# A change to a kernel

A Trainium2 kernel in raw Bass. Each change is traced through the code before it is run; then its result is given, and at the end why.

## The inputs

From the reference program:

~~~python
D_MODEL = 1024
BATCH = 1
SEQ = 128
DEPTH = 1
DEC_BATCH = 1
DEC_SEQ = 1024
PAST_LEN = 256
GRID_W = 64
GLA_HEADS = 4
GLA_DV = (D_MODEL // 2) // GLA_HEADS
GLA_DK = GLA_DV // 2
GLA_GATE_RANK = 16
GLA_GATE_NORM = 16.0
GLA_CHUNK = 64
HEAD_DIM = 64
ATT_HEADS = (D_MODEL // 2) // HEAD_DIM
KV_HEADS = ATT_HEADS // 4
Q_BLOCK = 128
ROPE_THETA = 10000.0
ROPE_AXIS_PAIRS = HEAD_DIM // 4
N_EXPERTS = 32
TOP_K = 4
EXPERT_FF = D_MODEL
SWIGLU_LIMIT = 7.0
SWIGLU_ALPHA = 1.702
RMS_EPS = 1e-6
SPLIT_SIZES = (GLA_HEADS * GLA_DK, GLA_HEADS * GLA_DK, GLA_HEADS * GLA_DV, GLA_HEADS * GLA_DV,
               GLA_GATE_RANK, GLA_GATE_RANK,
               ATT_HEADS * HEAD_DIM, KV_HEADS * HEAD_DIM, KV_HEADS * HEAD_DIM)
D_IN = sum(SPLIT_SIZES)
D_MIX = GLA_HEADS * GLA_DV + ATT_HEADS * HEAD_DIM
kernel_name = "hybrid_gla_gqa_moe_diffusion_step"
~~~

The reference program's inputs, by name, type and shape:

~~~text
x_prompt: float32 [1, 128, 1024]
x_sample: float32 [1, 1024, 1024]
c: float32 [1, 1024]
cache_k: float32 [1, 1, 256, 2, 64]
cache_v: float32 [1, 1, 256, 2, 64]
state_gla_fwd: float32 [1, 1, 4, 64, 128]
state_gla_bwd: float32 [1, 1, 4, 64, 128]
c_ctx: float32 [1024]
w_ada: float32 [1, 1024, 6144]
b_ada: float32 [1, 6144]
norm_mix: float32 [1, 1024]
w_in: float32 [1, 1024, 2336]
w_gate_f: float32 [1, 16, 256]
b_gate_f: float32 [1, 256]
w_gate_b: float32 [1, 16, 256]
b_gate_b: float32 [1, 256]
gla_norm: float32 [1, 128]
q_norm: float32 [1, 64]
k_norm: float32 [1, 64]
w_out: float32 [1, 1024, 1024]
norm_ffn: float32 [1, 1024]
w_router: float32 [1, 1024, 32]
b_router: float32 [1, 32]
w_gu: float32 [1, 32, 1024, 2048]
b_gu: float32 [1, 32, 2048]
w_down: float32 [1, 32, 1024, 1024]
b_down: float32 [1, 32, 1024]
final_norm: float32 [1024]
~~~

## The kernel

This version passes the check below. Parts that the changes do not touch are left out, as marked.

~~~python
import concourse.bass as bass
from concourse import mybir
from contextlib import ExitStack, contextmanager
P = 128
class Chain:
    def __init__(self, eng, sem):
        self.eng, self.sem, self.base, self.n = eng, sem, 0, 0
    def start(self, base=0):
        self.base, self.n = base, 0
    def link(self, ins):
        ins.then_inc(self.sem, 1)
        self.n += 1
        self.eng.wait_ge(self.sem, self.base + self.n)
def trunk_kernel(nc, t_in, t_out):
    F32, I32, U32 = mybir.dt.float32, mybir.dt.int32, mybir.dt.uint32
    ALU, ACT, AX = mybir.AluOpType, mybir.ActivationFunctionType, mybir.AxisListType
    ds = bass.ds
    DM = t_in["x_sample"].shape[2]
    KT = DM // P
    NS = t_in["x_sample"].shape[1] // P
    NT = NS + 1
    TOK = NT * P
    DIN = t_in["w_in"].shape[2]
    HD = t_in["q_norm"].shape[1]
    NH, GH, DV = 8, 4, P
    NKV = t_in["cache_k"].shape[3]
    NC = t_in["cache_k"].shape[2] // P
# ... lines 28 to 30 left out
    FF = t_in["w_down"].shape[2]
    EPS = 1e-6
    H = 512
    KEYS = (NS + NC) * P
# ... lines 35 to 43 left out
    BF = mybir.dt.bfloat16
# ... lines 45 to 58 left out
    def spread(row, n=P):
        return row.rearrange("(o n) -> o n", o=1).broadcast_to([n, row.shape[0]])
    ctx = ExitStack()
    with ctx:
        W = 53200
        AR = ctx.enter_context(nc.sbuf_tensor("arena", [P, W], F32))
        PS = ctx.enter_context(nc.psum_tensor("psum", [P, 8 * H], F32))
        sems = {}
        def sem(name):
            if name not in sems:
                sems[name] = nc.alloc_semaphore(name=name)
            return sems[name]
# ... lines 71 to 83 left out
        def ar(at, n, rows=P, r0=0):
            assert at + n <= W
            return AR[r0:r0 + rows, at:at + n]
        def r3(ap, a):
            return ap.rearrange("p (a b) -> p a b", a=a)
        qkT = r3(ar(0, 4 * TOK), 4)
        v_all = r3(ar(4608, NT * H), NT)
        ga_all = r3(ar(9216, NT * H), NT)
        qaT = r3(ar(13824, 4 * TOK), 4)
        kaT = ar(18432, TOK + NC * P)
        va = r3(ar(19840, (NT + NC) * P), NT + NC)
# ... lines 95 to 114 left out
        def sm(n, rows=P):
# ... lines 116 to 118 left out
        to = [52736]
        def kept(n, rows=P):
            to[0] += n
            return ar(to[0] - n, n, rows)
        ident = kept(P)
# ... lines 124 to 134 left out
        D = ar(22400, 4 * TOK).rearrange("p (d q t) -> p d q t", d=2, q=2)
        RING_B = [r3(ar(27008 + 4096 * i, 4096), KT) for i in range(3)]
        ab = [ar(41088 + TOK * i, TOK) for i in range(2)]
        lg = [ar(43392 + TOK * i, TOK) for i in range(2)]
        pre = ar(45696, TOK)
        keep = ar(46848, TOK)
# ... lines 141 to 147 left out
        S = r3(ar(36224, H), 4)
        St = r3(ar(36736, H), 4)
        seen = ar(37248, H).bitcast(I32)
        Sb = ar(27008, NT * 2 * H).rearrange("p (g u h c) -> p g u h c", g=NT, u=4, h=2)
        eq = ar(41088, H)
        ekc = ar(41600, H)
        qf = ar(42112, H)
        kfc = ar(42624, H)
# ... lines 156 to 170 stand in the diff
        h2T = ar(46592, DM)
        junkE = ar(47616, H).bitcast(mybir.dt.bfloat16)
        w_rt = r3(ar(48128, KT * NE), KT)
        zeros = ar(49984, DM)
        h2s = ar(6144, DM).bitcast(BF)
        spares = r3(ar(51072, TOPK * NE), TOPK)
        raw = [ar(at, 2048) for at in [13824 + 2048 * i for i in range(6)] + [5632 + 2048 * i for i in range(4)] + [50688]]
# ... lines 178 to 185 left out
        ys = [ar(DM * i, DM) for i in range(2)]
        xf = [ar(2 * DM + DM * i, DM) for i in range(2)]
        mG = [ar(4 * DM, DM), ar(5 * DM, DM)]
        fn = ar(6 * DM, DM)
        yf = [ar(7 * DM + DM * i, DM) for i in range(2)]
# ... lines 191 to 197 left out
        mx, nmx, rs, rrs = sm(8), sm(8), sm(8), sm(8)
# ... lines 199 to 211 left out
        def bank(b, n=H, off=0):
            return PS[:, b * H + off:b * H + off + n]
        def bc(ap, n):
            p_, a_ = ap.shape
            return ap.unsqueeze(2).broadcast_to([p_, a_, n])
        def wait(eng, sem_, value):
            eng.wait_ge(sem_, value)
            if not isinstance(value, int):
                eng.wait_ge(sem("ident_in"), 16)
        def settle(eng, steps):
            eng.sem_inc(sem(steps), 1)
        with stage("const_set norms_in pads_out modc_in modl_in w_in_in x_in0 x_in1 rope_in1") as block:
            @block.sync
            def _(sp):
                sp.dma_start(crow[0:KT, :], t_in["c"][0].rearrange("(j p) -> j p", p=P)).then_inc(sem("cond_in"), 16)
                sp.dma_start(crow[KT:2 * KT, :], t_in["c_ctx"].rearrange("(j p) -> j p", p=P)).then_inc(sem("cond_in"), 16)
                sp.dma_start(ident, t_in["ident"]).then_inc(sem("ident_in"), 16)
# ... lines 229 to 242 left out
            def _(act):
# ... lines 244 to 248 left out
                act.dma_start(nw[:, 0:HD], spread(t_in["q_norm"][0])).then_inc(sem("norms_in"), 16)
                act.dma_start(nw[:, HD:2 * HD], spread(t_in["k_norm"][0])).then_inc(sem("norms_in"), 16)
# ... lines 251 to 257 left out
                nc.scalar.activation(sgc, bank(7, 2 * KT), ACT.Sigmoid).then_inc(sem("cond_sig"), 1)
# ... lines 259 to 266 left out
            def _(pool):
# ... lines 268 to 274 left out
                nc.gpsimd.tensor_copy(identb, ident).then_inc(sem("const_set"), 1)
                pool.wait_ge(sem("braw_in"), 32)
                for i in range(3):
# ... lines 278 to 282 left out
                    if i < 2:
                        pool.wait_ge(sem("bias_part"), i + 1)
                        nc.gpsimd.tensor_tensor(braw, braw, bparts[i], ALU.subtract).then_inc(sem("bias_rest"), 1)
            @block.vector
            def _(dve):
                dve.wait_ge(sem("cond_sig"), 1)
                nc.vector.tensor_tensor(scT, bank(7, 2 * KT), sgc, ALU.mult).then_inc(sem("scT_ready"), 1)
                dve.wait_ge(sem("brow_in"), 32)
                own = Chain(dve, sem("own_a0"))
                for n in range(4):
                    piece = mrow[:, n * H:(n + 1) * H]
                    dve.wait_ge(sem("ada1_made"), n + 1)
                    add = nc.vector.tensor_tensor(piece, bank(n)[0:2, :], brow[:, n * H:(n + 1) * H], ALU.add)
                    if n < 2:
                        add.then_inc(sem("mod1_ready"), 1)
                    else:
                        own.link(add)
                        nc.vector.scalar_tensor_tensor(piece, piece, 1.0, nrow[:, (n - 2) * H:(n - 1) * H],
                                                       ALU.add, ALU.mult).then_inc(sem("mod1_ready"), 1)
            @block.tensor
            def _(pe):
                pe.wait_ge(sem("cond_in"), 32)
                pe.wait_ge(sem("ident_in"), 16)
                nc.tensor.transpose(bank(7, 2 * KT), crow, ident[0:2 * KT, 0:2 * KT]).then_inc(sem("condT_made"), 1)
# ... lines 307 to 494 left out
        with stage("pads_out state_in vecs_ready seen_in") as block:
# ... lines 496 to 546 left out
            def _(dve):
# ... lines 548 to 576 left out
                def ada(n):
                    to = mrow2[n % 2]
# ... lines 579 to 582 left out
                    add = nc.vector.tensor_tensor(to, bank(6 + n % 2)[0:2, :], brow2[n % 2], ALU.add)
                    if n in (4, 5):
                        own.link(add)
                        dve.wait_ge(sem("nrow2_in"), 32)
                        add = nc.vector.scalar_tensor_tensor(to, to, 1.0, nrow2[n % 2], ALU.add, ALU.mult)
# ... lines 588 to 617 left out
        with stage("pads_out seen_in") as block:
# ... lines 619 to 644 left out
            def _(pool):
# ... lines 646 to 649 left out
                with pool.Fori(0, NS) as i:
                    wait(pool, sem("stepped"), i)
                    for d, g in enumerate((i + 1, NS - i)):
                        for half in range(2):
                            rows = slice(64 * half, 64 * half + 64)
# ... lines 655 to 660 left out
            def _(dve):
                own = Chain(dve, sem("own_b2"))
                dve.wait_ge(sem("vecs_ready"), 1)
                def decay_keys(g):
                    wait(dve, sem("ek_made"), g + 1)
                    wait(dve, sem("kf_transposed"), g)
                    nc.vector.tensor_tensor(r4(kf), kT_tile(g), r4(ek), ALU.mult).then_inc(sem("kf_made"), 1)
                def keep_sums(g):
                    wait(dve, sem("sums_made"), g + 1)
                    for half in range(2):
                        rows = slice(64 * half, 64 * half + 64)
# ... lines 672 to 696 left out
            def _(pe):
                def turn(g):
                    wait(pe, sem("kf_made"), g + 1)
                    wait(pe, sem("kTM_made"), g)
                    for u in range(4):
                        last = nc.tensor.transpose(bank(0, P, u * P), kf[:, u * P:(u + 1) * P], ident)
                    last.then_inc(sem("kf_transposed"), 1)
                def add(g):
# ... lines 705 to 717 left out
        with stage("pads_out") as block:
            @block.scalar
            def _(act):
                def grow(g):
                    wait(act, sem("qk_decayed"), g)
                    nc.scalar.activation(r4(eq), D_tile(g), ACT.Exp, scale=1.0 / 16).then_inc(sem("eq_made"), 1)
                    nc.scalar.activation(r4(ekc), D_tile(g), ACT.Exp, scale=-1.0 / 16).then_inc(sem("ekc_made"), 1)
# ... lines 725 to 743 left out
            def _(dve):
                own = Chain(dve, sem("own_c"))
                dve.wait_ge(sem("sc_cleared"), 2)
                dve.wait_ge(sem("seen_in"), 16)
                def decay(g):
# ... lines 749 to 753 left out
                    nc.vector.tensor_tensor(r4(kfc), kT_tile(g), r4(ekc), ALU.mult).then_inc(sem("qk_decayed"), 1)
# ... lines 755 to 759 left out
                def gated(g):
                    own.start(g)
                    wait(dve, sem("o_squared"), g + 1)
                    nc.vector.tensor_reduce(so4, r3(osq, GH), AX.X, ALU.add).then_inc(sem("osq_read"), 1)
                    wait(dve, sem("osq_read"), g + 1)
                    nc.vector.tensor_scalar(vo4, so4, 1.0 / DV, EPS, ALU.mult, ALU.add).then_inc(sem("o_mean"), 1)
# ... lines 766 to 770 left out
                    nc.vector.tensor_tensor(gg, on, gg, ALU.mult).then_inc(sem("gla_done"), 1)
# ... lines 772 to 779 left out
            def _(pe):
                def score(g):
                    wait(pe, sem("qk_decayed"), g + 1)
                    wait(pe, sem("gla_masked"), g * 2)
                    for half in range(2):
                        rows = slice(64 * half, 64 * half + 64)
                        for u in range(4):
                            last = nc.tensor.matmul(bank(half, P, u * P), kfc[rows, u * P:(u + 1) * P], qf[rows, u * P:(u + 1) * P],
                                                    start=True, stop=True)
                    last.then_inc(sem("gla_scored"), 1)
                def mix(g):
                    wait(pe, sem("gla_done"), g)
                    wait(pe, sem("gla_masked"), g * 2 + 2)
                    for q in range(2):
                        out = bank(2 + q, 2 * P)
                        for d in range(2):
                            u = 2 * d + q
                            nc.tensor.matmul(out, qf[:, u * P:(u + 1) * P],
                                             Sb[:, ds(g, 1), u, :, :].rearrange("p o h c -> p (o h c)"), start=(d == 0), stop=False)
                        for half in range(2):
                            h = 2 * q + half
                            for d in range(2):
                                u = 2 * d + q
                                last = nc.tensor.matmul(bank(2 + q, P, half * P), sc[half][:, u * P:(u + 1) * P],
                                                        v_all[:, ds(g, 1), h * DV:(h + 1) * DV].rearrange("p o c -> p (o c)"),
                                                        start=False, stop=(half == 1 and d == 1))
                    last.then_inc(sem("gla_made"), 1)
                score(0)
                with pe.Fori(0, NT - 1) as g:
                    mix(g)
                    score(g + 1)
# ... lines 811 to 818 stand in the diff
                for a in range(NC):
                    sp.dma_start(kc[:, a, :], t_in["cache_k"][0, 0, a * P:(a + 1) * P].rearrange("s h d -> s (h d)")).then_inc(sem("cache_in"), 16)
                    sp.dma_start(va[:, NT + a, :], t_in["cache_v"][0, 0, a * P:(a + 1) * P].rearrange("s h d -> s (h d)")).then_inc(sem("cache_in"), 16)
# ... lines 822 to 955 stand in the diff
            j0 = c % 4 * 2
            if c < 8:
                lo = c // 4 * FF
                return w_gu_v[ds(e, 1), :, j0:j0 + 2, lo:lo + FF].rearrange("o p j n -> (o p) j n")
            return w_dn_v[ds(e, 1), :, j0:j0 + 2, :].rearrange("o p j n -> (o p) j n")
        def slot_of(c):
            return c if c < RAW_SLOTS else 7
        def raw_chunk(c):
            return r3(raw[slot_of(c)], 2)
        with stage(" ".join(f"w_in{c}" for c in range(EARLY))) as block:
            @block.sync
            def _(sp):
# ... lines 968 to 976 left out
                with sp.Fori(1, NT) as g:
# ... lines 978 to 982 left out
            def _(act):
                for c in range(EARLY):
                    act.dma_start(raw_chunk(c), chunk_src(0, c)).then_inc(sem(f"w_in{c}"), 16)
                act.wait_ge(sem("zeroed"), 1)
                for a in range(NT + 1):
                    act.dma_start(moe_d[a * P:(a + 1) * P, :], zeros).then_inc(sem("zeros_out"), 16)
                act.dma_start(h2_d[2 * TOK:2 * (TOK + PADS), :].rearrange("(p h) c -> p (h c)", h=2),
                              zeros.bitcast(BF)).then_inc(sem("zeros_out"), 16)
# ... lines 991 to 997 stand in the diff
                def h2_hi(g):
                    wait(act, sem("h2_made"), g + 1)
                    wait(act, sem("h2_out"), g * 16)
                    nc.scalar.activation(h2s.rearrange("p (h q c) -> p h q c", h=2, q=2)[:, :, 0, :],
                                         h2.rearrange("p (h c) -> p h c", h=2), ACT.Copy).then_inc(sem("h2_hi_made"), 1)
                def turned_h2(b):
                    wait(act, sem("h2_transposed"), b + 1)
                    wait(act, sem("routed"), b)
                    nc.scalar.activation(h2T, PS[:, 4 * H:6 * H], ACT.Copy).then_inc(sem("h2T_made"), 1)
                def gates_exp(b):
                    wait(act, sem("top_made"), b + 1)
                    nc.scalar.activation(exg, top8[:, 0:TOPK], ACT.Exp, bias=ntop, accum_out=gsum).then_inc(sem("gates_exp"), 1)
# ... lines 1010 to 1013 left out
                nc.scalar.activation(h2s.rearrange("p (h q c) -> p h q c", h=2, q=2)[:, :, 0, :],
                                     h2.rearrange("p (h c) -> p h c", h=2), ACT.Copy).then_inc(sem("h2_hi_made"), 1)
                with act.Fori(1, NT) as g:
# ... lines 1017 to 1020 left out
                    h2_hi(g)
                turned_h2(NT - 1)
                gates_exp(NT - 1)
            @block.gpsimd
            def _(pool):
                nc.gpsimd.memset(zeros, 0.0).then_inc(sem("zeroed"), 1)
# ... lines 1027 to 1034 stand in the diff
                def scatter(b):
                    wait(pool, sem("entries_made"), b + 1)
                    settle(pool, "pool_steps")
                    for k in range(TOPK):
                        pool.indirect_dma_start(out=list_d, out_offset=bass.IndirectOffsetOnAxis(ap=sloti[:, k:k + 1].bitcast(U32), axis=0),
                                                in_=ent[:, 4 * k:4 * k + 4], in_offset=None).then_inc(sem("listed_out"), 16)
# ... lines 1041 to 1043 left out
                with pool.Fori(1, NT - 1) as g:
# ... lines 1045 to 1048 left out
                pool.sem_inc(sem("mix_staged"), 1)
# ... lines 1050 to 1054 left out
            def _(dve):
                own = Chain(dve, sem("own_e"))
                FRONT_LINKS, BACK_LINKS = 1, 12
                def front(g, latent):
                    gate = mE[0 if latent else 1][0]
                    wait(dve, sem("projected"), g + 1)
                    wait(dve, sem("x1_out"), g * 16)
                    nc.vector.tensor_tensor(x1, PS[:, 0:DM], gate, ALU.mult).then_inc(sem("mix_gated"), 1)
                    wait(dve, sem("mix_gated"), g + 1)
                    wait(dve, sem("xr_in"), g * 16 + 16)
                    nc.vector.tensor_tensor(x1, x1, xr, ALU.add).then_inc(sem("x1_made"), 1)
                def norm(g, latent):
                    _, scale, shift = mE[0 if latent else 1]
                    wait(dve, sem("x1_squared"), g + 1)
                    nc.vector.tensor_scalar(msq, ss, 1.0 / DM, EPS, ALU.mult, ALU.add).then_inc(sem("x1_mean"), 1)
# ... lines 1070 to 1073 left out
                    nc.vector.tensor_tensor(h2, h2, shift, ALU.add).then_inc(sem("h2_made"), 1)
                    wait(dve, sem("h2_hi_made"), g + 1)
                    parts_of = h2s.rearrange("p (h q c) -> p h q c", h=2, q=2)
                    nc.vector.tensor_tensor(parts_of[:, :, 1, :], h2.rearrange("p (h c) -> p h c", h=2), parts_of[:, :, 0, :],
                                            ALU.subtract).then_inc(sem("h2_split"), 1)
                def pick(b):
# ... lines 1080 to 1085 left out
                    nc.vector.tensor_scalar(ntop, top8[:, 0:1], -1.0, None, ALU.mult).then_inc(sem("top_made"), 1)
                    own.link(nc.vector.tensor_copy(idxf, top8i))
                    own.link(nc.vector.tensor_scalar(picked, expert, idxf[:, 0:1], None, ALU.is_equal))
                    for k in range(1, TOPK):
                        ins = nc.vector.scalar_tensor_tensor(picked, expert, idxf[:, k:k + 1], picked, ALU.is_equal, ALU.add)
                        if k < TOPK - 1:
                            own.link(ins)
                    ins.then_inc(sem("picked_made"), 1)
                def enter(b):
# ... lines 1095 to 1104 left out
                    for k in range(TOPK):
                        ins = nc.vector.scalar_tensor_tensor(spares[:, k], expert, idxf[:, k:k + 1], place, ALU.is_equal, ALU.mult,
                                                             accum_out=slotf[:, k:k + 1])
# ... lines 1108 to 1112 left out
                with dve.Fori(1, NT) as g:
# ... lines 1114 to 1123 left out
                own.link(nc.vector.tensor_scalar(cnti, bank(6, NE), float(UNIT - 1), None, ALU.add))
                own.link(nc.vector.tensor_scalar(cnti, cnti, 6, None, ALU.arith_shift_right))
                own.link(nc.vector.tensor_scalar(ntl, cnti, 1.0, None, ALU.max))
                own.link(nc.vector.memset(tstart[:, 0:1], 0))
                own.link(nc.vector.tensor_tensor_scan(tstartf, ones[:, 0:NE], ntl, 0.0, ALU.mult, ALU.add))
                nc.vector.tensor_copy(tstart[:, 1:NE + 1], tstartf).then_inc(sem("tiles_known"), 1)
                nc.vector.tensor_scalar(tlast, tstartf, -1.0, None, ALU.add).then_inc(sem("tiles_known"), 1)
# ... lines 1131 to 1147 stand in the diff
                                                start=(j == 0), stop=(j == KT - 1))
                    if a == 1:
                        last.then_inc(sem("projected"), 1)
                def turn_h2(b):
                    wait(pe, sem("h2_made"), b + 1)
                    wait(pe, sem("h2T_made"), b)
                    for j in range(KT):
                        last = nc.tensor.transpose(PS[:, 4 * H + j * P:4 * H + (j + 1) * P], h2[:, j * P:(j + 1) * P], ident)
                    last.then_inc(sem("h2_transposed"), 1)
                def route(b):
                    wait(pe, sem("h2T_made"), b + 1)
                    wait(pe, sem("top_made"), b)
                    for j in range(KT):
                        last = nc.tensor.matmul(bank(6, NE), h2T[:, j * P:(j + 1) * P], w_rt[:, j, :], start=(j == 0), stop=(j == KT - 1))
# ... lines 1162 to 1218 left out
        B_GATE, B_UP, B_Y, B_ACT, B_X = range(5)
        with stage("") as block:
# ... lines 1221 to 1237 left out
            def _(pool):
# ... lines 1239 to 1242 left out
                nc.gpsimd.tensor_copy(slots, padid.broadcast_to([P, DELAY + 1])).then_inc(sem("held_made"), 1)
                pool.sem_inc(sem("x_turned"), 1)
# ... lines 1245 to 1250 left out
                def shift(j, fresh):
# ... lines 1252 to 1258 left out
                    else:
                        pool.sem_inc(sem("taken"), 1)
                    nc.gpsimd.tensor_copy(held[:, 2:2 * DELAY + 2], moved).then_inc(sem("taken"), 1)
                def add_up(j):
# ... lines 1263 to 1265 left out
                    pool.indirect_dma_start(out=moe_halves,
                                            out_offset=bass.IndirectOffsetOnAxis(ap=held.bitcast(U32)[:, 2 * DELAY:2 * DELAY + 1], axis=0),
                                            in_=yo, in_offset=None, compute_op=ALU.add).then_inc(sem("added_up"), 16)
# ... lines 1269 to 1293 left out
            def _(act):
                def bias_in(e, lo, hi_, name):
                    act.dma_start(brows[0:3, lo:hi_], bias_d[ds(e, 1), :, lo:hi_].rearrange("o r n -> (o r) n")).then_inc(sem(name), 16)
# ... lines 1297 to 1378 left out
            def _(dve):
# ... lines 1380 to 1382 left out
                def lo(e, c):
# ... lines 1384 to 1427 left out
            def _(pe):
                def turn_x(j):
                    wait(pe, sem("gathered"), j * 16 + 16)
                    to = bank(B_X).bitcast(BF)
# ... lines 1432 to 1439 left out
                def bias(b, lo):
# ... lines 1441 to 1485 left out
        with stage("") as block:
# ... lines 1487 to 1503 left out
            def _(act):
                def body(g, slot, n):
# ... lines 1506 to 1508 left out
                    to = t_out["y_prompt"][0] if n is None else t_out["y_sample"][0, ds(g * P - P, P), :]
# ... lines 1510 to 1539 left out
def constants(NS, NT, NE, LISTW, HD, grid_w=64, theta=10000.0):
    import numpy as np
    out = {"ident": np.eye(P, dtype=np.float32)}
    col, row = np.arange(P)[None, :], np.arange(P)[:, None]
# ... lines 1544 to 1566 left out
def kernel(**inputs):
# ... lines 1568 to 1573 left out
    t_in, t_out, given = {}, {}, {}
    for n, a in arrays.items():
        given[f"in_{n}"] = a
        t_in[n] = nc.dram_tensor(f"in_{n}", a.shape, mybir.dt.from_np(a.dtype), kind="ExternalInput").ap()
    for n, shape in _OUTS:
        t_out[n] = nc.dram_tensor(f"out_{n}", shape, mybir.dt.float32, kind="ExternalOutput").ap()
# ... lines 1580 to 1582 left out
~~~

## The check

Each version is built for the chip and then run in the instruction-level simulator with its race detector on. The run must end, and the outputs must be finite and agree with the reference within bounds. A version can fail by a data race, a semaphore race, a deadlock, NaN or inf, wrong values, a read of memory that it has not written, or a refusal by the build. The simulator fills memory that was never written with NaN and refuses most reads of bytes that still belong to an earlier tile.

## Change 1, to the kernel above

~~~diff
--- before.py
+++ after.py
@@ -156,15 +156,17 @@
         sc = [ar(43136 + H * i, H) for i in range(2)]
         osq = ar(44160, H)
         on = ar(44672, H)
-        oatt = r3(ar(36224, NT * H), NT)
+        oattT = r3(ar(36224, 4 * TOK), 4)
         qst = ar(45184, H)
-        pr = [ar(45696 + KEYS * i, KEYS) for i in range(2)]
-        pT = [ar(48256 + KEYS * i, KEYS) for i in range(2)]
+        pr = [ar(45696 + 2 * KEYS * i, 2 * KEYS) for i in range(2)]
+        pT = [ar(at, 2 * KEYS) for at in (22400, 6144)]
+        share = ar(24960, H)
+        mx3, c_sum, c_share = ar(25472, 3), ar(25475, NH), ar(25483, NH)
         kc = r3(ar(50816, NC * P), NC)
         w_out = r3(ar(27008, KT * DM), KT)
         mE = [[ar(3 * DM * c + DM * i, DM) for i in range(3)] for c in range(2)]
         xr = ar(41472, DM)
-        mixs = ar(42496, DM)
+        mixs = ar(42496, H)
         x1 = ar(43520, DM)
         h2 = ar(44544, DM)
         mixT = ar(45568, DM)
@@ -811,8 +813,23 @@
                 mix(NT - 1)
         SCALE = float(HD) ** -0.5
         RG = NH // NKV
-        AHEAD = 2
-        head = lambda hh: (hh // RG, hh % RG)
+        PAIRS = NS * RG
+        BLOCKS = NS + NC
+        T_BANKS, O_BANK = (5, 6), 7
+        heads_rows = lambda v: slice(HD * v, HD * v + HD)
+        def cycles(eng, cycle):
+            for r in range(1, RG):
+                cycle(0, r)
+            with eng.Fori(1, NS) as t:
+                for r in range(RG):
+                    cycle(t, r)
+            cycle(NS, 0)
+            cycle(NS, 1)
+        scores_on = lambda t: not isinstance(t, int) or t < NS
+        mixes_on = lambda t, r: not isinstance(t, int) or t * RG + r >= 2
+        turns_on = lambda t, r: not isinstance(t, int) or t * RG + r <= PAIRS
+        closes = lambda t, r, at: r == at and not (isinstance(t, int) and t == 0)
+        t_bank = lambda m, i: T_BANKS[(m + i) % 2]
         with stage("pads_out mE_in w_out_in") as block:
             @block.sync
             def _(sp):
@@ -822,134 +839,201 @@
                 for c in range(2):
                     for i, r in enumerate((2, 4, 3)):
                         sp.dma_start(mE[c][i], spread(mod_d[c, r])).then_inc(sem("mE_in"), 16)
-                for j in range(KT):
+                for j in range(KT // 2):
                     sp.dma_start(w_out[:, j, :], w_out_v[:, j, :]).then_inc(sem("w_out_in"), 16)
+                for v in range(NKV):
+                    rows = t_in["w_out"][0, H + v * RG * HD:H + (v + 1) * RG * HD, :].rearrange("(r d) n -> d r n", d=HD)
+                    sp.dma_start(w_out[heads_rows(v), KT // 2:KT, :], rows).then_inc(sem("w_out_in"), 16)
             @block.gpsimd
             def _(pool):
                 def q_slices(g, n):
                     for r in range(RG):
                         if n is not None:
-                            wait(pool, sem("scored"), n + RG + r + 1)
+                            wait(pool, sem("scored"), n * 3 + r * 3 + 3)
                         nc.gpsimd.tensor_copy(qst[:, r * P:(r + 1) * P], qaT[:, r, ds(g * P, P)]).then_inc(sem("q_staged"), 1)
                 q_slices(1, None)
                 with pool.Fori(2, NT) as g:
-                    q_slices(g, g * NH - 2 * NH)
-                for r in range(AHEAD):
-                    pool.wait_ge(sem("scored"), (NS - 1) * NH + RG + r + 1)
-                    pool.sem_inc(sem("q_staged"), 1)
+                    q_slices(g, g * RG - 2 * RG)
             @block.scalar
             def _(act):
+                def exps(n, r):
+                    for v in range(NKV):
+                        at = v * RG + r
+                        wait(act, sem("max_made"), n * 2 + v + 1)
+                        nc.scalar.activation(pr[r % 2][:, v * KEYS:(v + 1) * KEYS], PS[:, v * KEYS:(v + 1) * KEYS], ACT.Exp,
+                                             bias=nmx[:, at:at + 1], scale=SCALE, accum_out=rs[:, at:at + 1]).then_inc(sem("exp_made"), 1)
                 act.wait_ge(sem("kcT_made"), 1)
-                nc.scalar.activation(kaT[:, TOK:TOK + NC * P], bank(7, NC * P), ACT.Copy).then_inc(sem("kcT_kept"), 1)
+                nc.scalar.activation(kaT[:, TOK:TOK + NC * P], bank(O_BANK, NC * P), ACT.Copy).then_inc(sem("kcT_kept"), 1)
                 act.wait_ge(sem("c_shifted"), 1)
-                nc.scalar.activation(pr[0][:, 0:NH * P], pr[0][:, 0:NH * P], ACT.Exp, scale=SCALE).then_inc(sem("c_exp"), 1)
+                nc.scalar.activation(pr[1][:, 0:NH * P], pr[1][:, 0:NH * P], ACT.Exp, scale=SCALE).then_inc(sem("c_exp"), 1)
                 act.wait_ge(sem("c_transposed"), 1)
-                nc.scalar.activation(pT[0][:, 0:NH * P], PS[:, 2 * H:4 * H], ACT.Copy).then_inc(sem("c_pT"), 1)
-                act.wait_ge(sem("max_made"), 1)
-                nc.scalar.activation(pr[0], PS[:, 0:KEYS], ACT.Exp, bias=nmx[:, 0:1], scale=SCALE,
-                                     accum_out=rs[:, 0:1]).then_inc(sem("exp_made"), 1)
-                with act.Fori(0, NS) as t:
-                    for hh in range(NH):
-                        n = t * NH + hh
-                        nx = (hh + 1) % NH
-                        wait(act, sem("p_transposed"), n * 3 + 1)
-                        nc.scalar.activation(pT[hh % 2][:, 0:H], bank(6), ACT.Copy).then_inc(sem("pT_first"), 1)
-                        wait(act, sem("max_made"), n + 2)
-                        nc.scalar.activation(pr[nx % 2], PS[:, (nx % 2) * 3 * H:(nx % 2) * 3 * H + KEYS], ACT.Exp,
-                                             bias=nmx[:, nx:nx + 1], scale=SCALE, accum_out=rs[:, nx:nx + 1]).then_inc(sem("exp_made"), 1)
+                nc.scalar.activation(pT[1][:, 0:NH * P], PS[:, T_BANKS[0] * H:(T_BANKS[0] + 2) * H], ACT.Copy).then_inc(sem("c_pT"), 1)
+                exps(0, 0)
+                act.wait_ge(sem("shares_spread"), 1)
+                nc.scalar.activation(share, bank(T_BANKS[0]), ACT.Copy).then_inc(sem("share_kept"), 1)
+                def cycle(t, r):
+                    n = t * RG + r
+                    m, p = n - 1, (r - 1) % 2
+                    if turns_on(t, r):
+                        for i in range(2):
+                            wait(act, sem("p_turned"), m * 5 + i + 1)
+                            nc.scalar.activation(pT[p][:, i * KEYS:i * KEYS + H], bank(t_bank(r - 1, i)), ACT.Copy).then_inc(sem("pT_act"), 1)
+                    if scores_on(t):
+                        exps(n, r)
+                    if closes(t, r, 0):
+                        wait(act, sem("shares_spread"), t + 1)
+                        wait(act, sem("norm_done"), t)
+                        nc.scalar.activation(share, bank(T_BANKS[0]), ACT.Copy).then_inc(sem("share_kept"), 1)
+                cycles(act, cycle)
             @block.vector
             def _(dve):
                 own = Chain(dve, sem("own_d"))
+                c_scores = r3(PS[:, T_BANKS[0] * H:(T_BANKS[0] + 2) * H], NH)
+                c_weights = r3(pr[1][:, 0:NH * P], NH)
                 dve.wait_ge(sem("c_scored"), 1)
-                own.link(nc.vector.tensor_reduce(mx, r3(PS[:, 0:NH * P], NH), AX.X, ALU.max))
-                nc.vector.tensor_tensor(r3(pr[0][:, 0:NH * P], NH), r3(PS[:, 0:NH * P], NH), bc(mx, P), ALU.subtract).then_inc(sem("c_shifted"), 1)
+                own.link(nc.vector.tensor_reduce(mx, c_scores, AX.X, ALU.max))
+                nc.vector.tensor_tensor(c_weights, c_scores, bc(mx, P), ALU.subtract).then_inc(sem("c_shifted"), 1)
+                own_l = Chain(dve, sem("own_dl"))
+                def peaks(n, r):
+                    own_l.start(n * 3)
+                    for a in range(3):
+                        wait(dve, sem("scored"), n * 3 + a + 1)
+                        last = nc.vector.tensor_reduce(mx3[:, a:a + 1], PS[:, a * H:min((a + 1) * H, KEYS)], AX.X, ALU.max)
+                    own_l.link(last)
+                    own_l.link(nc.vector.tensor_reduce(mx[:, r:r + 1], mx3, AX.X, ALU.max))
+                    nc.vector.tensor_scalar(nmx[:, r:r + 1], mx[:, r:r + 1], -SCALE, None, ALU.mult).then_inc(sem("max_made"), 1)
+                    own_l.link(nc.vector.tensor_reduce(mx[:, RG + r:RG + r + 1], PS[:, KEYS:2 * KEYS], AX.X, ALU.max))
+                    nc.vector.tensor_scalar(nmx[:, RG + r:RG + r + 1], mx[:, RG + r:RG + r + 1], -SCALE, None, ALU.mult).then_inc(sem("max_made"), 1)
+                def close(g, mixed):
+                    wait(dve, sem("mixed"), mixed)
+                    wait(dve, sem("share_kept"), g + 1)
+                    nc.vector.tensor_tensor(oattT[:, :, ds(g * P, P)], r3(bank(O_BANK), RG), r3(share, RG), ALU.mult).then_inc(sem("norm_done"), 1)
                 dve.wait_ge(sem("c_exp"), 1)
-                own.link(nc.vector.tensor_reduce(rs, r3(pr[0][:, 0:NH * P], NH), AX.X, ALU.add))
-                own.link(nc.vector.reciprocal(rrs, rs))
+                own.link(nc.vector.tensor_reduce(c_sum, c_weights, AX.X, ALU.add))
+                nc.vector.reciprocal(c_share, c_sum).then_inc(sem("c_shares"), 1)
+                peaks(0, 0)
                 dve.wait_ge(sem("c_mixed"), 1)
-                nc.vector.tensor_tensor(r3(oatt[:, 0, :], NH), r3(bank(4), NH), bc(rrs, HD), ALU.mult).then_inc(sem("c_done"), 1)
-                own_l = Chain(dve, sem("own_dl"))
-                def top(n, hh):
-                    wait(dve, sem("scored"), n + 1)
-                    own_l.link(nc.vector.tensor_reduce(mx[:, hh:hh + 1], PS[:, (hh % 2) * 3 * H:(hh % 2) * 3 * H + KEYS], AX.X, ALU.max))
-                    nc.vector.tensor_scalar(nmx[:, hh:hh + 1], mx[:, hh:hh + 1], -SCALE, None, ALU.mult).then_inc(sem("max_made"), 1)
-                top(0, 0)
-                with dve.Fori(0, NS) as t:
-                    own_l.start(t * 2 * NH + 1)
-                    def finish(n, hh):
-                        wait(dve, sem("mixed"), n + 1)
-                        own_l.link(nc.vector.reciprocal(rrs[:, hh:hh + 1], rs[:, hh:hh + 1]))
-                        nc.vector.tensor_scalar(oatt[:, ds(t + 1, 1), hh * HD:(hh + 1) * HD], bank(7, HD, hh % RG * P + head(hh)[0] * HD).unsqueeze(1),
-                                                rrs[:, hh:hh + 1], None, ALU.mult).then_inc(sem("head_done"), 1)
-                    for hh in range(NH):
-                        n = t * NH + hh
-                        top(n + 1, (hh + 1) % NH)
-                        if hh >= 1:
-                            finish(n - 1, hh - 1)
-                        wait(dve, sem("p_transposed"), n * 3 + 2)
-                        nc.vector.tensor_copy(pT[hh % 2][:, H:2 * H], bank(6)).then_inc(sem("pT_rest"), 1)
-                        wait(dve, sem("p_transposed"), n * 3 + 3)
-                        nc.vector.tensor_copy(pT[hh % 2][:, 2 * H:KEYS], bank(6, 2 * P)).then_inc(sem("pT_rest"), 1)
-                    finish(n, NH - 1)
+                dve.wait_ge(sem("share_kept"), 1)
+                nc.vector.tensor_tensor(oattT[:, :, 0:P], r3(bank(O_BANK), RG), r3(share, RG), ALU.mult).then_inc(sem("norm_done"), 1)
+                def cycle(t, r):
+                    n = t * RG + r
+                    m, p = n - 1, (r - 1) % 2
+                    if turns_on(t, r):
+                        q = (r - 1) % RG
+                        wait(dve, sem("exp_made"), n * 2)
+                        if closes(t, r, 1):
+                            wait(dve, sem("shares_spread"), t + 1)
+                        nc.vector.reciprocal(rrs[:, q:q + RG + 1:RG], rs[:, q:q + RG + 1:RG]).then_inc(sem("rrs_made"), 1)
+                    if scores_on(t):
+                        peaks(n, r)
+                    if turns_on(t, r):
+                        for i in range(2, 5):
+                            wait(dve, sem("p_turned"), m * 5 + i + 1)
+                            if i < 4:
+                                to = pT[p][:, (i - 2) * KEYS + H:(i - 2) * KEYS + 2 * H]
+                                nc.vector.tensor_copy(to, bank(t_bank(r - 1, i))).then_inc(sem("pT_dve"), 1)
+                            else:
+                                to = pT[p].rearrange("p (v k) -> p v k", v=NKV)[:, :, 2 * H:KEYS]
+                                nc.vector.tensor_copy(to, r3(bank(t_bank(r - 1, i)), NKV)).then_inc(sem("pT_dve"), 1)
+                    if closes(t, r, 1):
+                        close(t, n - 1)
+                cycles(dve, cycle)
             @block.tensor
             def _(pe):
                 pe.wait_ge(sem("cache_in"), 16 * 2 * NC)
                 for a in range(NC):
-                    last = nc.tensor.transpose(bank(7, P, a * P), kc[:, a, :], ident)
+                    last = nc.tensor.transpose(bank(O_BANK, P, a * P), kc[:, a, :], ident)
                 last.then_inc(sem("kcT_made"), 1)
                 for hh in range(NH):
-                    v, r = head(hh)
-                    rows = slice(HD * v, HD * v + HD)
-                    last = nc.tensor.matmul(PS[:, hh * P:(hh + 1) * P], qaT[rows, r, 0:P], kaT[rows, 0:P], start=True, stop=True)
+                    v, r = hh // RG, hh % RG
+                    last = nc.tensor.matmul(PS[:, T_BANKS[0] * H + hh * P:T_BANKS[0] * H + (hh + 1) * P], qaT[heads_rows(v), r, 0:P],
+                                            kaT[heads_rows(v), 0:P], start=True, stop=True)
                 last.then_inc(sem("c_scored"), 1)
+                def score(n, r):
+                    wait(pe, sem("q_staged"), n + 1)
+                    for v, lo, hi_ in ((0, 0, H), (1, 0, H // 2), (1, H // 2, H // 2 + H), (0, H, 2 * H), (1, H // 2 + H, KEYS), (0, 2 * H, KEYS)):
+                        ins = nc.tensor.matmul(PS[:, v * KEYS + lo:v * KEYS + hi_], qst[heads_rows(v), r * P:(r + 1) * P],
+                                               kaT[heads_rows(v), P + lo:P + hi_], start=True, stop=True)
+                        if v == 0:
+                            ins.then_inc(sem("scored"), 1)
+                def spread_shares(shares):
+                    for r in range(RG):
+                        for v in range(NKV):
+                            at = v * RG + r
+                            last = nc.tensor.matmul(bank(T_BANKS[0])[heads_rows(v), r * P:(r + 1) * P],
+                                                    shares[:, at:at + 1].broadcast_to([P, HD]), ident, start=True, stop=True)
+                    last.then_inc(sem("shares_spread"), 1)
+                pe.wait_ge(sem("kcT_kept"), 1)
+                score(0, 0)
                 pe.wait_ge(sem("c_exp"), 1)
                 for hh in range(NH):
-                    last = nc.tensor.transpose(PS[:, 2 * H + hh * P:2 * H + (hh + 1) * P], pr[0][:, hh * P:(hh + 1) * P], ident)
+                    last = nc.tensor.transpose(PS[:, T_BANKS[0] * H + hh * P:T_BANKS[0] * H + (hh + 1) * P], pr[1][:, hh * P:(hh + 1) * P], ident)
                 last.then_inc(sem("c_transposed"), 1)
                 pe.wait_ge(sem("c_pT"), 1)
-                for hh in range(NH):
-                    v, r = head(hh)
-                    last = nc.tensor.matmul(bank(4, HD, hh * HD), pT[0][:, hh * P:(hh + 1) * P], va[:, 0, v * HD:(v + 1) * HD], start=True, stop=True)
+                for v in range(NKV):
+                    last = nc.tensor.matmul(bank(O_BANK)[heads_rows(v)], va[:, 0, v * HD:(v + 1) * HD], pT[1][:, v * H:(v + 1) * H], start=True, stop=True)
                 last.then_inc(sem("c_mixed"), 1)
-                pe.wait_ge(sem("c_done"), 1)
-                pe.wait_ge(sem("kcT_kept"), 1)
-                def score(a, hh, tile):
-                    v, r = head(hh)
-                    rows = slice(HD * v, HD * v + HD)
-                    if a == 0 and v == 0:
-                        wait(pe, sem("q_staged"), tile * RG + (r + 1))
-                    w = min(H, KEYS - a * H)
-                    last = nc.tensor.matmul(bank((hh % 2) * 3 + a, w), qst[rows, r * P:(r + 1) * P],
-                                            kaT[rows, P + a * H:P + a * H + w], start=True, stop=True)
-                    if a == 2:
-                        last.then_inc(sem("scored"), 1)
-                for hh in range(AHEAD):
-                    for a in range(3):
-                        score(a, hh, 0)
-                with pe.Fori(0, NS) as t:
-                    for hh in range(NH):
-                        n = t * NH + hh
-                        v = head(hh)[0]
-                        later = ((hh + AHEAD) % NH, t + (hh + AHEAD) // NH)
-                        def turn(k0, k1):
-                            for k in range(k0, k1):
-                                last = nc.tensor.transpose(bank(6, P, (k - k0) * P), pr[hh % 2][:, k * P:(k + 1) * P], ident)
-                            last.then_inc(sem("p_transposed"), 1)
-                        wait(pe, sem("exp_made"), n + 1)
-                        wait(pe, sem("pT_rest"), n * 2)
-                        turn(0, 4)
-                        score(0, *later)
-                        wait(pe, sem("pT_first"), n + 1)
-                        turn(4, 8)
-                        score(1, *later)
-                        wait(pe, sem("pT_rest"), n * 2 + 1)
-                        turn(8, NS + NC)
-                        score(2, *later)
-                        for k in range(NS + NC):
-                            if k == 8:
-                                wait(pe, sem("pT_rest"), n * 2 + 2)
-                            last = nc.tensor.matmul(bank(7, P, hh % RG * P), pT[hh % 2][:, k * P:(k + 1) * P], va[:, 1 + k, :], start=(k == 0), stop=(k == NS + NC - 1))
-                        last.then_inc(sem("mixed"), 1)
+                pe.wait_ge(sem("c_shares"), 1)
+                spread_shares(c_share)
+                def cycle(t, r):
+                    n = t * RG + r
+                    m, q = n - 1, (r - 2) % RG
+                    def turn(i):
+                        if not turns_on(t, r):
+                            return
+                        blocks = ([(i % 2, i // 2 * 4 + k) for k in range(4)] if i < 4 else [(v, 8 + k) for v in range(NKV) for k in range(BLOCKS - 8)])
+                        for at, (v, k) in enumerate(blocks):
+                            last = nc.tensor.transpose(bank(t_bank(r - 1, i), P, at * P),
+                                                       pr[(r - 1) % 2][:, v * KEYS + k * P:v * KEYS + (k + 1) * P], ident)
+                        last.then_inc(sem("p_turned"), 1)
+                    def mix(k0, k1):
+                        if not mixes_on(t, r):
+                            return
+                        for k in range(k0, k1):
+                            for v in range(NKV):
+                                last = nc.tensor.matmul(bank(O_BANK)[heads_rows(v), q * P:(q + 1) * P], va[:, 1 + k, v * HD:(v + 1) * HD],
+                                                        pT[r % 2][:, v * KEYS + k * P:v * KEYS + (k + 1) * P], start=(k == 0), stop=(k == BLOCKS - 1))
+                        if k1 == BLOCKS:
+                            last.then_inc(sem("mixed"), 1)
+                    early = isinstance(t, int) and t == 0 and r == 1
+                    if turns_on(t, r):
+                        wait(pe, sem("exp_made"), n * 2 - 1)
+                        if not early:
+                            wait(pe, sem("pT_dve"), m * 3 - 1)
+                        if r == 1:
+                            wait(pe, sem("share_kept"), t + 1)
+                        turn(0)
+                    if scores_on(t):
+                        wait(pe, sem("exp_made"), n * 2)
+                        score(n, r)
+                    if turns_on(t, r):
+                        wait(pe, sem("exp_made"), n * 2)
+                        if not early:
+                            wait(pe, sem("pT_dve"), m * 3)
+                        turn(1)
+                    if mixes_on(t, r):
+                        wait(pe, sem("pT_act"), m * 2)
+                        wait(pe, sem("pT_dve"), m * 3)
+                        if r == 2:
+                            wait(pe, sem("norm_done"), t + 1)
+                    mix(0, 3)
+                    if turns_on(t, r):
+                        wait(pe, sem("pT_act"), m * 2 + 1)
+                        turn(2)
+                    mix(3, 6)
+                    if turns_on(t, r):
+                        wait(pe, sem("pT_act"), m * 2 + 2)
+                        turn(3)
+                    mix(6, 8)
+                    if turns_on(t, r):
+                        wait(pe, sem("pT_dve"), m * 3 + 1)
+                        turn(4)
+                    if closes(t, r, 0):
+                        wait(pe, sem("rrs_made"), n)
+                        wait(pe, sem("pT_dve"), m * 3 + 2)
+                        spread_shares(rrs)
+                    mix(8, BLOCKS)
+                cycles(pe, cycle)
         w_gu_v = t_in["w_gu"][0].rearrange("e (j p) n -> e p j n", p=P)
         w_dn_v = t_in["w_down"][0].rearrange("e (j p) n -> e p j n", p=P)
         def chunk_src(e, c):
@@ -991,7 +1075,7 @@
                 def turned_mix(g):
                     wait(act, sem("mix_transposed"), g + 1)
                     wait(act, sem("projected"), g)
-                    nc.scalar.activation(mixT, PS[:, 2 * H:4 * H], ACT.Copy).then_inc(sem("mixT_made"), 1)
+                    nc.scalar.activation(mixT[:, 0:H], bank(2), ACT.Copy).then_inc(sem("mixT_made"), 1)
                 def square(g):
                     wait(act, sem("x1_made"), g + 1)
                     nc.scalar.activation(junkE, x1, ACT.Square, accum_out=ss).then_inc(sem("x1_squared"), 1)
@@ -1027,8 +1111,9 @@
                 pool.wait_ge(sem("pads_out"), 16)
                 def stage_mix(g):
                     wait(pool, sem("mix_transposed"), g)
-                    nc.gpsimd.tensor_copy(mixs[:, 0:H], ga_all[:, ds(g, 1), :].rearrange("p o c -> p (o c)"))
-                    nc.gpsimd.tensor_copy(mixs[:, H:2 * H], oatt[:, ds(g, 1), :].rearrange("p o c -> p (o c)")).then_inc(sem("mix_staged"), 1)
+                    nc.gpsimd.tensor_copy(mixs, ga_all[:, ds(g, 1), :].rearrange("p o c -> p (o c)")).then_inc(sem("mix_staged"), 1)
+                    wait(pool, sem("projected"), g)
+                    nc.gpsimd.tensor_copy(r3(mixT[:, H:2 * H], 4), oattT[:, :, ds(g * P, P)]).then_inc(sem("attT_made"), 1)
                 def norm(g):
                     wait(pool, sem("x1_mean"), g + 1)
                     nc.gpsimd.tensor_tensor(rstd, msq, negh[:, 0:1], ALU.pow).then_inc(sem("x1_rstd"), 1)
@@ -1131,17 +1216,18 @@
             @block.tensor
             def _(pe):
                 pe.wait_ge(sem("mE_in"), 16 * 6)
-                pe.wait_ge(sem("w_out_in"), 16 * KT)
+                pe.wait_ge(sem("w_out_in"), 16 * (KT // 2 + NKV))
                 pe.wait_ge(sem("w_rt_in"), 16)
                 def turn_mix(g):
                     wait(pe, sem("mix_staged"), g + 1)
                     wait(pe, sem("mixT_made"), g)
-                    for j in range(KT):
-                        last = nc.tensor.transpose(PS[:, 2 * H + j * P:2 * H + (j + 1) * P], mixs[:, j * P:(j + 1) * P], ident)
+                    for j in range(KT // 2):
+                        last = nc.tensor.transpose(bank(2, P, j * P), mixs[:, j * P:(j + 1) * P], ident)
                     last.then_inc(sem("mix_transposed"), 1)
                 def project(g, a):
                     if a == 0:
                         wait(pe, sem("mixT_made"), g + 1)
+                        wait(pe, sem("attT_made"), g + 1)
                         wait(pe, sem("mix_gated"), g)
                     for j in range(KT):
                         last = nc.tensor.matmul(bank(a), mixT[:, j * P:(j + 1) * P], w_out[:, j, a * H:(a + 1) * H],
~~~

### Trace

1. The diff in order.
- Buffers: `oatt` becomes `oattT` (36224, 4·TOK). `pr` grows to 2·KEYS each. `pT` moves to 22400 and 6144. `share`, `mx3`, `c_sum` and `c_share` are new at 24960 to 25491. `mixs` is halved.
- Helpers: `cycles`, `scores_on`, `turns_on`, `mixes_on`, `closes`, `t_bank`; T banks 5 and 6, O bank 7.
- SP: the upper half of `w_out` arrives as NKV DMAs in a permuted order.
- Pool: new `scored` thresholds for `qst`.
- ACT, DVE, PE: attention is rewritten around pairs, with semaphores `pT_act`, `pT_dve`, `p_turned`, `rrs_made`, `shares_spread`, `share_kept`, `norm_done`.
- Projection stage: ACT copies bank 2 only. Pool copies `oattT` into the upper half of `mixT` (`attT_made`). PE transposes four blocks.

2. Sizes. NS=8, NC=2, NT=9, TOK=1152, KEYS=1280, NH=8, NKV=2, RG=4, PAIRS=32. `oattT` spans 36224..40832. `pr` spans 45696..48256 and 48256..50816, where `kc` starts. `pT[0]` is 22400..24960, `share` ..25472, and the smalls end at 25491, below `w_out` at 27008. `pT[1]` is 6144..8704, above `mE` (ends 6144) and below `ga_all` (9216). These bytes belonged to `D` and `v_all`, which no printed attention line reads. No overlap.

3. Cycle numbers. n runs 1..3, then 4..31 in the loop, then 32 and 33. Cycle n turns pair n-1, scores pair n and mixes pair n-2. At n=32 scoring is off; at n=33 turning is off too, and pair 31 is mixed. Every pair 0..31 is scored, turned and mixed once, pair 0 being scored before the cycles.

4. Scores. Pair columns 0..2560 fill banks 0..4. The pieces go to v0 bank 0, v1 the second half of bank 2 (1280..1536), v1 bank 3, v0 bank 1, v1 bank 4, v0 the first half of bank 2. Each stays in one bank. The two `start=True` writes in bank 2 are complete groups on disjoint columns; by the Trainium skill's PSUM page the flag clears bits and not data, so both survive. Could two row tiles collide there? Three matmuls lie between them, and v1's next one uses the same row tile, so its bank 2 write is followed by another on that tile before v0 arrives. `peaks` reads bank 0 after `scored` 3n+1, bank 1 after 3n+2, and bank 2 onward after 3n+3, which is the last matmul.

5. Do ACT and DVE meet in bank 2? After `max_made` 2n+1, ACT reads 0..1280, whose tail 1024..1280 is in bank 2. DVE then reads 1280..2560, whose head is in bank 2. Nothing orders these two reads. The PSUM page counts read against read on one bank and quadrant as a collision on silicon. No bytes are shared and neither access writes. DVE reads its 256 bank 2 columns first (about 0.27 us), while ACT reaches bank 2 only after 1024 columns (about 0.85 us), so the actual streams are apart unless DVE starts late. This stays open as a risk: it depends on whether the check treats unordered reads as a bank conflict.

6. Reuse of score banks. `score(n)` waits `exp_made` 2n, which is both exps of pair n-1, and those waited for the DVE maxima. Safe. `qst` slice r for tile g waits `scored` 3((g-2)·4+r)+3, exactly the pair that used it. PE waits `q_staged` n+1; 4 are made first and 28 in the loop, making 32.

7. `own_l`: three links per `peaks`, base 3n. Pair 0 reaches 3; pair 1 starts at 3. Consistent. `mx3` is written by three reductions on an in-order engine and the third is linked before it is read.

8. T banks. Turn 5m+i uses parity m+i, equal to parity r-1+i since 4t is even. turn(0) needs the previous pair's i=3, count 3(m-1)+2 = 3m-1. turn(1) needs i=4, count 3m. turn(2) and turn(3) need ACT's 2m+1 and 2m+2. turn(4) needs 3m+1. All match the printed waits. At n=1 the early branch skips 3m-1 = -1; bank 5 is covered by `share_kept` 1 and bank 6 by `c_pT`.

9. The shares use bank 5 at r=0. There turn(3) has parity (-1+3)%2=0, bank 5, and its copy is `pT_dve` 3m+2, which is waited. At r=1 turn(0) uses bank 5 and waits `share_kept` t+1; one initial increment plus one per t gives t+1. `rrs_made` is n after cycle n, so r=0 sees all eight columns. DVE rewrites columns 0 and 4 at r=1 only after `shares_spread` t+1. For q=3 the slice 3:8:4 is columns 3 and 7. The matmul gives sum_k share[k]·ident[k,q] = share[q] on 64 partitions, with index v·4+r. Correct orientation.

10. `pr` and `pT` reuse. `exps(n)` overwrites pair n-2's `pr`; ACT has first waited `p_turned` 5(n-1)+1, after all turns of n-2. At n=1, `pr[1]` was last read by the context sum, closed by `c_shares` through `shares_spread` 1. Writes into `pT` for pair n-1 wait for a turn issued after mix(n-3); the TensorE page says matmuls complete in program order. Mixing pair n-2 waits `pT_act` 2m and `pT_dve` 3m; at n=33 these are 64 and 96, the totals produced.

11. O bank. v0 and v1 accumulate on partitions 0..63 and 64..127, so their zero regions are different quadrants and interleaving is legal. The next q's `start` clears bits only after the previous group ended. `close(t)` waits `mixed` 4t; cycle n leaves n-1, so r=1 gives 4t. PE at r=2 waits `norm_done` t+1. The last close at (8,1) needs `mixed` 32 and `share_kept` 9, both produced.

12. Deadlock walk at n=4. PE turn(0), score 4, turn(1); ACT copies, then waits for the maxima; DVE makes `rrs`, then the maxima, then copies turns 2 and 3. PE turns 2, 3, 4 need ACT's copies and DVE's first; the spread needs DVE's second. ACT then copies `share`. At n=5 DVE closes after PE's mix and PE waits only at n=6. No cycle. At the head, PE scores pair 0 before `c_exp`; DVE shifts before waiting for it; ACT's exps of pair 0 follow `c_pT`. It runs through.

13. Projection. `w_out` DMAs number 4+2=6, and the wait is 96. Row 64v+d, chunk 4+r holds feature H+256v+64r+d, which is `oattT`'s partition and chunk. `attT_made` g+1 precedes project(g), and Pool waits `projected` g before overwriting. Pool publishes `mix_staged` before that wait, so PE's transpose is not held. The loop bodies of this stage are left out. The remaining `sem_inc` on `mix_staged` suits a dummy last transpose, but whether a dummy project would need a tenth `attT_made` cannot be read.

14. Weighing. The printed counts close on all four engines. The riskiest new access is the pair of reads in bank 2 of step 5: bytes are disjoint, both are reads, and the time gap favours no overlap, yet no semaphore closes it. Behind it come the unseen loops of step 13. The likelier forecast is a pass, with a bank conflict as the main alternative.

Verdict before the run: it passes the check (chance of passing: 66 in 100).

### Result

The version failed with a data race.

~~~text
PsumBankConflict: PSUM bank conflict (core 0): PE WRITE(psum) and the earlier PE WRITE(psum) both use PSUM bank 2, partitions 0-31, and nothing orders them: the earlier instruction is PE instruction #975 and engine PE is only synchronized with PE instructions through #965. PSUM collision: two Tensor Engine matmuls from different row tiles (stationary operands at SBUF partitions 64 and 0, tiling mode 64x128) write the same PSUM bank quadrant (partitions 0-127 and 0-127) without ordering. The PE array runs different row tiles of one tiling mode concurrently; on trn2 this is NRT error 1004 (PSUM_COLLISION) at 4 or more fp32 columns per matmul and silently wrong sums at 1-2 columns.
Prior Instruction I-2685 :  PE Matmult out=[dt.float32@psum_set+1280:[[4096, 128], [1, 256]]] in=[dt.float32@arena_set+3423360:[[53200, 64], [1, 256]], dt.float32@arena_set+3449984:[[53200, 64], [1, 128]]] start_tensor_calc=True stop_tensor_calc=True tile_size=(64, 128) tile_position=(64, 0) 
Current Instruction I-2689 :  PE Matmult out=[dt.float32@psum_set+1024:[[4096, 128], [1, 256]]] in=[dt.float32@arena_set+19584:[[53200, 64], [1, 256]], dt.float32@arena_set+45184:[[53200, 64], [1, 128]]] start_tensor_calc=True stop_tensor_calc=True tile_size=(64, 128) tile_position=(0, 0)  update:S[scored]++1
~~~

## Trying a fix

The message names two PE writes in PSUM bank 2: I-2685 from row tile 64, columns 1280 to 1535, and I-2689 from row tile 0, columns 1024 to 1279. In `score` they are the pieces `(1, 0, H // 2)` and `(0, 2 * H, KEYS)`. The change's `v * KEYS + lo` packing makes both heads share that bank; step 4 relied on queue distance, which orders no completion across row tiles. PE needs a completion wait before the later piece: `scored` at `n * 3 + 2` comes from the bank 1 piece, issued after I-2685, and needs no new semaphore. The same packing lets ACT's exponential of head 0 read bank 2 beside DVE's maximum of head 1, step 5's risk. Both bank 2 maxima must finish before the first `max_made`.

~~~diff
--- before.py
+++ after.py
@@ -902,6 +902,6 @@
                     own_l.link(last)
                     own_l.link(nc.vector.tensor_reduce(mx[:, r:r + 1], mx3, AX.X, ALU.max))
+                    own_l.link(nc.vector.tensor_reduce(mx[:, RG + r:RG + r + 1], PS[:, KEYS:2 * KEYS], AX.X, ALU.max))
                     nc.vector.tensor_scalar(nmx[:, r:r + 1], mx[:, r:r + 1], -SCALE, None, ALU.mult).then_inc(sem("max_made"), 1)
-                    own_l.link(nc.vector.tensor_reduce(mx[:, RG + r:RG + r + 1], PS[:, KEYS:2 * KEYS], AX.X, ALU.max))
                     nc.vector.tensor_scalar(nmx[:, RG + r:RG + r + 1], mx[:, RG + r:RG + r + 1], -SCALE, None, ALU.mult).then_inc(sem("max_made"), 1)
                 def close(g, mixed):
@@ -953,4 +953,6 @@
                     wait(pe, sem("q_staged"), n + 1)
                     for v, lo, hi_ in ((0, 0, H), (1, 0, H // 2), (1, H // 2, H // 2 + H), (0, H, 2 * H), (1, H // 2 + H, KEYS), (0, 2 * H, KEYS)):
+                        if lo == 2 * H:
+                            wait(pe, sem("scored"), n * 3 + 2)
                         ins = nc.tensor.matmul(PS[:, v * KEYS + lo:v * KEYS + hi_], qst[heads_rows(v), r * P:(r + 1) * P],
                                                kaT[heads_rows(v), P + lo:P + hi_], start=True, stop=True)
~~~

The wait counts a matmul issued two pieces earlier, so it cannot block itself, and it covers the row tile 64 write to bank 2. Moving the second maximum forward keeps three `own_l` links and two `max_made` increments per pair, and orders DVE's bank 2 read before ACT's. No space or semaphore is added. The remaining risk is a fault hidden behind the first, most likely in the left-out loops of the projection stage. A pass is likelier than not. Chance of passing: 80 in 100.

The patched version passed the check.

The run confirms the patched version under the check, with no chip run. The wait cures the reported fault; it covers the earlier write because matmuls complete in program order. That makes "orders no completion across row tiles" false: what lacks is a bar to concurrent execution. Neither hunk was run alone, so the DVE one is unproven. It orders more than bank 2 needs: head 0's exponential also waits for head 1's reads of banks 3 and 4.

## Why change 1 failed

The rule is the PSUM page's in the Trainium skill: different row tiles may not write one bank at the same time, and software must order them. Before the change each head had three whole banks, and in the head loop a bank was scored again only behind an `exp_made` wait.

Whether a chip would be harmed is unclear: three matmuls lie between the two writes, so they may never overlap.

The trace in hindsight. Step 4 went wrong. It asked the exact question, "Could two row tiles collide there?", and closed it because "Three matmuls lie between them" and v1's next one uses the same row tile. Both facts are right, but distance in issue order is not a wait. In `score` the one printed wait, on `q_staged`, stood before the loop, so PE never waited between the pieces. The step should have ended as an open fault.

Step 5 saw that ACT's exponential of columns 0 to 1280 and DVE's reduction from 1280 both read bank 2 unordered. The PSUM page counts two readers as a collision, so an estimate of times could not close it. The step left it open. Step 14 then named this pair the riskiest new access, which passed over the two PE writes, and forecast a pass on the time gap. The patched version finishes the whole second reduction, by its `own_l` link, before the first `max_made`. Whether the check would have stopped at these two reads was not run.

To carry over. When matmuls from different row tiles of one tiling mode, here with stationary operands at partitions 0 and 64, write one PSUM bank in the same 32-partition quadrant, look for a completion wait or an explicit drain between the two writes; disjoint columns and matmuls issued in between are neither. Check any two engines that touch one bank and quadrant as well, two readers included: there look for a completion wait between the two accesses.
